# A change to a kernel

A Trainium2 kernel in Tile. Each change is traced through the code before it is run; then its result is given, and at the end why.

## The inputs

From the reference program:

~~~python
D_MODEL = 1024
BATCH = 1
SEQ = 512
DEPTH = 2
GRID_W = 64
CTX_LEN = 256
Q_BLOCK = 128
ROPE_BASE = 10000.0
LN_EPS = 1e-5
RMS_EPS = 1e-6
MLA_HEADS = 8
MLA_Q_RANK = 256
MLA_KV_RANK = 128
MLA_NOPE_DIM = 64
MLA_ROPE_DIM = 32
MLA_V_DIM = 64
MLA_SCALE = (MLA_NOPE_DIM + MLA_ROPE_DIM) ** -0.5
HG_HEADS = 4
HG_KEY_DIM = 128
HG_VAL_DIM = 128
HG_CHUNK = 64
HG_SCALE = HG_KEY_DIM ** -0.5
DIFF_HEADS = 4
DIFF_HEAD_DIM = 64
DIFF_V_DIM = 2 * DIFF_HEAD_DIM
DIFF_SCALE = DIFF_HEAD_DIM ** -0.5
BRANCH_WIDTH = 512
N_BRANCHES = 3
FF_HIDDEN = -(-8 * D_MODEL // (3 * 256)) * 256
DEEPNORM_ALPHA = (2 * DEPTH) ** 0.25
DEEPNORM_BETA = (8 * DEPTH) ** -0.25
IN_SPLITS = (
    MLA_Q_RANK, MLA_KV_RANK, MLA_ROPE_DIM,
    HG_HEADS * HG_KEY_DIM, HG_HEADS * HG_KEY_DIM,
    HG_HEADS * HG_KEY_DIM, HG_HEADS * HG_VAL_DIM,
    HG_HEADS * HG_VAL_DIM,
    DIFF_HEADS * 2 * DIFF_HEAD_DIM, DIFF_HEADS * 2 * DIFF_HEAD_DIM, DIFF_HEADS * DIFF_V_DIM,
)
~~~

The reference program's inputs, by name, type and shape:

~~~text
x: float32 [1, 512, 1024]
c: float32 [1, 1024]
ctx: float32 [1, 256, 1024]
c_ctx: float32 [1024]
w_mod: float32 [2, 1024, 6144]
b_mod: float32 [2, 6144]
w_in: float32 [2, 1024, 4512]
mla_q_norm: float32 [2, 256]
mla_kv_norm: float32 [2, 128]
w_uq: float32 [2, 256, 768]
w_ukv: float32 [2, 128, 1024]
hg_lb_logits: float32 [2, 2, 512]
hg_norm: float32 [2, 128]
diff_lambda: float32 [2, 4, 64]
diff_subln: float32 [2, 128]
w_branch: float32 [2, 3, 512, 1024]
w_gate: float32 [2, 3, 1024, 1024]
b_gate: float32 [2, 3, 1024]
w_o: float32 [2, 1024, 1024]
ln1_g: float32 [2, 1024]
ln1_b: float32 [2, 1024]
w_ff1: float32 [2, 1024, 5632]
w_ff2: float32 [2, 2816, 1024]
ln2_g: float32 [2, 1024]
ln2_b: float32 [2, 1024]
~~~

## The kernel

This version passes the check below. Parts that the changes do not touch are left out, as marked.

~~~python
import math
from contextlib import ExitStack
import numpy as np
import concourse.bass as bass
import concourse.tile as tile
from concourse import mybir
from concourse._compat import with_exitstack
F32 = mybir.dt.float32
F32R = mybir.dt.float32r
U8 = mybir.dt.uint8
AF = mybir.ActivationFunctionType
ALU = mybir.AluOpType
AX = mybir.AxisListType
P = 128
D = 1024
NK = 8
TX, TC, T = 512, 256, 768
XO = TC
DEPTH = 2
# ... lines 20 to 30 left out
XT = [2, 3, 4, 5]
CT = [0, 1]
def mmcost(n):
    return max(n, 250) * 0.000422
def rope_tables(rot):
    rows, gw = TX // 64, 64
# ... lines 37 to 41 left out
def const_arrays():
# ... lines 43 to 48 left out
        same = (i[:, None] // (2 * b)) == (i[None, :] // (2 * b))
# ... lines 50 to 67 left out
    rk = np.zeros((P, 4, 2, 32), np.float32)
# ... lines 69 to 75 left out
    sel = np.zeros((5, 2), np.float32)
    for j in range(2):
        sel[j, j] = sel[2 + j, j] = sel[4, j] = 1.0
    out["k_sel"] = sel
    cv = np.zeros((P, 8), np.float32)
# ... lines 81 to 86 left out
        self.clock, self.eng = clock, eng
# ... lines 88 to 92 left out
class Clock:
    def __init__(self, nc):
        self.nc = nc
        self.at = dict(tensor=0.0, vector=0.0, scalar=0.0, gpsimd=0.0, sync=0.0, dma=0.0)
# ... lines 97 to 107 left out
    def spans(ap):
        dims = [list(d) for d in ap.ap]
        pitch = dims[0][0]
        lo = ap.offset % pitch if pitch > 0 else ap.offset
# ... lines 112 to 120 left out
    def over(self, log, ap, eng=None):
# ... lines 122 to 129 left out
    def ready(self, *aps):
        return max(self.over(self.wrote, ap) for ap in aps)
# ... lines 132 to 135 left out
    def next(self, key, bufs):
        r = self.rings.get(key, ())
        return self.whole(r[-bufs]) if len(r) >= bufs else 0.0
# ... lines 139 to 143 left out
    def note(self, eng, op, a, k):
# ... lines 145 to 147 left out
        n = sizes[0] if eng == "tensor" else max(sizes[:3])
        start = self.at[eng]
        for x in ins:
            start = max(start, self.over(self.wrote, x, eng if eng == "tensor" else None))
# ... lines 152 to 154 left out
        start = max(start, self.over(self.used, outs[0], eng))
        if op == "dma_start":
            self.at[eng] = start + (0.53 if eng == "sync" else 1.1)
            self.at["dma"] = max(self.at["dma"], start + 0.6) + outs[0].size() * 4 / 360e3
            end = self.at["dma"] + 1.4
        else:
            if eng == "tensor":
                slow = op == "transpose" or n < 250 or ins[0].dtype == F32
                c, lat = max(n * (0.00084 if slow else 0.000422), 0.03) * (2 if ins[0].dtype == F32 and op != "transpose" and n < 250 else 1), 0.2
            elif eng == "vector":
                c, lat = 0.065 + n * (0.00052 if op == "tensor_copy" else 0.00065 if op == "tensor_scalar" else 0.00105), 0.15
            elif eng == "scalar":
# ... lines 167 to 170 left out
            self.at[eng] = start + c
            end = start + c + lat
        for o in outs:
            self.mark(self.wrote, o, end, eng)
        for x in ins + outs:
            self.mark(self.used, x, end, eng)
class At:
    def __init__(self, t):
        self.t = t
class Need:
    def __init__(self, tok):
        self.tok = tok
class Job:
    def __init__(self, body, load=None, n=0, eng="vector", cost=0.0):
        self.body, self.load, self.n, self.eng, self.cost = body, load, n, eng, cost
# ... lines 186 to 191 stand in the diff
        self.nc = self.ck = Clock(tc.nc)
        self.cnt = 0
        self.done = set()
        ec = ctx.enter_context
        self.cp = ec(tc.tile_pool(name="const", bufs=1))
        self.wp = ec(tc.tile_pool(name="wp", bufs=2, reuse_waits="tile"))
        self.hp = ec(tc.tile_pool(name="hp", bufs=2, reuse_waits="tile"))
        self.sp = ec(tc.tile_pool(name="sp", bufs=22, reuse_waits="tile"))
        self.smp = ec(tc.tile_pool(name="smp", bufs=16, reuse_waits="tile"))
        self.pp = ec(tc.tile_pool(name="pp", bufs=2, space=bass.MemoryType.PSUM, reuse_waits="tile"))
        self.dp = ec(tc.tile_pool(name="dp", bufs=1, space=bass.MemoryType.DRAM))
        self.kp = self.fp = None
        self.kctx = self.fctx = None
        self.jobs, self.side, self.every, self.tick = [], [], 0, 0
        self.jpos = 0
        self.cur = None
        self.wjobs = []
# ... lines 209 to 215 stand in the diff
        self.cnt += 1
        return f"{s}{self.cnt}"
    def slab(self, dt=F32):
        return self.sp.tile([P, T], dt, tag="s", name=self.nm("s"))
    def k6(self, shape, dt=F32):
        return self.ck.ring("k", 8, self.kp.tile(shape, dt, tag="k", name=self.nm("k")))
    def sm(self, n):
        return self.smp.tile([P, n], F32, tag=f"sm{n}", bufs=12 if n <= 2 else 3, name=self.nm("sm"))
    def bank(self):
        return self.ck.ring("b", 4, self.pp.tile([P, 512], F32, tag="b", bufs=4, name=self.nm("b")))
    def sbank(self):
        return self.ck.ring("S", 2, self.pp.tile([P, 1024], F32, tag="S", bufs=2, name=self.nm("S")))
    def dram(self, shape):
        return self.dp.tile(shape, F32, name=self.nm("d"))
    def ln4(self):
        return self.fp.tile([P, D], F32, tag="ln", bufs=6, name=self.nm("ln"))
    def openF(self):
        self.fctx = ExitStack()
        self.fp = self.fctx.enter_context(self.tc.tile_pool(name=self.nm("F"), bufs=4, reuse_waits="tile"))
    def closeF(self):
        self.fctx.close()
        self.fp = None
    def openM(self):
        self.kctx = ExitStack()
        self.kp = self.kctx.enter_context(self.tc.tile_pool(name=self.nm("M"), bufs=8, reuse_waits="tile"))
# ... lines 241 to 243 left out
    def add(self, job):
        if self.side and job.load is not None and self.every:
            self.tick += 1
            while self.tick >= self.every and self.side:
                self.tick -= self.every
                j = self.side.pop(0)
                self._add(j)
                while self.side and self.side[0].load is None:
                    self._add(self.side.pop(0))
        self._add(job)
    def _add(self, job):
        self.jobs.append(job)
        if job.load is not None:
            job.widx = len(self.wjobs)
            self.wjobs.append(job)
    def flush_side(self):
        while self.side:
            self._add(self.side.pop(0))
# ... lines 262 to 268 stand in the diff
            elif self.rawout[0] < 3:
                pool, j.rk, tag, bufs = self.wp, 0, "wr", 3
            elif j.late and self.fp is not None and self.rawout[1] < 1:
                pool, j.rk, tag, bufs = self.fp, 1, "wrf", 1
            else:
                return
            self.rawout[j.rk] += 1
            j.raw = self.ck.ring(tag, bufs, pool.tile([P, D], F32, tag=tag, bufs=bufs, name=self.nm("wr")))
            j.load(j.raw)
            self.wload += 1
    def split_w(self, hi, lo, raw, eng=None):
        nc = self.nc
        nc.scalar.copy(hi, raw)
        (eng or nc.vector).tensor_tensor(lo, raw, hi.bitcast(F32), ALU.subtract)
    def do_conv(self, upto):
        self.pump()
# ... lines 285 to 292 stand in the diff
            j.hi = self.ck.ring("wh", 3, self.wp.tile([P, D], F32R, tag="wh", bufs=3, name=self.nm("wh")))
            j.lo = self.ck.ring("wl", 3, self.wp.tile([P, D], F32R, tag="wl", bufs=3, name=self.nm("wl")))
            self.split_w(j.hi[:, :j.n], j.lo[:, :j.n], j.raw[:, :j.n], getattr(self.nc, j.eng))
            self.rawout[j.rk] -= 1
            self.wconv += 1
            self.pump()
    def ahead(self, i, n):
        while n and i + 1 < len(self.wjobs):
            i += 1
            n -= self.wjobs[i].conv is None
        return i + 1
    def dstep(self):
        if self.cur is None:
# ... lines 306 to 309 left out
            if job.load is not None:
                self.do_conv(self.ahead(job.widx, 1))
            self.cur = (job, job.body(job), [0], [None], self.jpos - 1)
            self.spent = 0.0
        job, gen, n, need, _ = self.cur
        if need[0] is not None:
            if need[0] not in self.done:
# ... lines 317 to 319 left out
        if self.modq and self.ck.ready(self.modq[0][0]()) <= self.ck.at["tensor"]:
            self.modq.pop(0)[1]()
        if job.load is not None and n[0] == 2 and not job.defer:
            self.do_conv(self.ahead(job.widx, 2))
        try:
            r = next(gen)
# ... lines 326 to 328 left out
        if isinstance(r, Need):
            if r.tok not in self.done:
# ... lines 331 to 335 left out
    def until(self, tok):
        while tok not in self.done:
            c = self.dstep()
            assert c is not None, (tok, self.cur and self.cur[3])
    def weave(self, lgen):
        owed = 0.0
        for r in lgen:
            if isinstance(r, Need):
                self.until(r.tok)
                owed = min(owed, 0.0)
                continue
            if isinstance(r, At):
                while self.ck.at["tensor"] < r.t - 0.1 and self.dstep() is not None:
                    pass
                continue
            owed += r
            while owed > 0.3:
                c = self.dstep()
                if c is None:
                    owed = 0.0
                    break
                owed -= c
    def drain(self):
        while self.jpos < len(self.jobs) or self.cur is not None:
            c = self.dstep()
            assert c is not None, self.cur[3]
    def split(self, hi, lo, src, lo_eng=None):
        nc = self.nc
        nc.scalar.copy(hi, src)
        (lo_eng or nc.vector).tensor_tensor(lo, src, hi.bitcast(F32), ALU.subtract)
# ... lines 366 to 370 left out
    def fm_body(self, nk, rhs, groups, evac, m=P, wofs=0, needs=None):
        def body(job):
            hi = job.hi[:].rearrange("p (k n) -> p k n", k=NK)
            lo = job.lo[:].rearrange("p (k n) -> p k n", k=NK)
            yield from self.fm_groups(lambda k: (hi[:, wofs + k, :m], lo[:, wofs + k, :m]), nk, rhs, groups, evac, m, needs)
        return body
    def fm_groups(self, wt, nk, rhs, groups, evac, m=P, needs=None):
        for gi, (o, n) in enumerate(groups):
            if needs:
                yield Need(needs[gi])
            ps = self.bank()
# ... lines 382 to 387 left out
            evac(ps, o, n)
            yield (6 if nk % 2 == 0 else 3) * mmcost(n)
    def hrhs(self, h):
        hi, lo = h
        return lambda k, o, n: (hi[:, k, o:o + n], lo[:, k, o:o + n])
    def load_fm(self, w, kt):
        def load(raw):
            n = w.shape[1]
            self.nc.sync.dma_start(
                raw[:].rearrange("p (k n) -> p k n", k=NK)[:, :kt, :n], w.rearrange("(k p) n -> p k n", p=P))
        return load
    def setup(self):
# ... lines 400 to 452 stand in the diff
        mv = self.mask[:].rearrange("p a b -> p (a b)")
        for a, b in ((0, 512), (512, NLEV * P)):
            mf = self.slab()
            nc.sync.dma_start(mf[:, :b - a], I["k_mask"][:, a:b])
            nc.vector.tensor_copy(mv[:, a:b], mf[:, :b - a])
        self.rm = cp.tile([P, TX], F32, name="rm")
        nc.sync.dma_start(self.rm[:], I["k_rope_m"])
        self.rk = cp.tile([P, 4, 2, 32], F32, name="rk")
        nc.sync.dma_start(self.rk[:].rearrange("p a b c -> p (a b c)"), I["k_rope_k"])
        cv = self.colv[0]
        lg = cv[:, 29:45].rearrange("p (a d n) -> p a d n", a=2, d=2)
        l0, l1 = lg[:, :, 0], lg[:, :, 1]
        def t8(s):
            return cp.tile([P, 2, 4], F32, name=s)
# ... lines 467 to 481 left out
        for l in range(DEPTH):
            li = 0.8 - 0.6 * math.exp(-0.3 * l)
            dl = self.slab()
            nc.gpsimd.dma_start(dl[:, :256], I["diff_lambda"][l:l + 1].rearrange("o a b -> o (a b)").to_broadcast([P, 256]))
            dv = dl[:, :256].rearrange("p (a b c) -> p a b c", a=2, b=2)
            pr = dl[:, 256:384].rearrange("p (a c) -> p a c", a=2)
            nc.vector.tensor_tensor(pr, dv[:, :, 0], dv[:, :, 1], ALU.mult)
            s2 = self.sm(2)
            nc.vector.tensor_reduce(s2[:], pr, AX.X, ALU.add)
            nc.scalar.activation(s2[:], s2[:], AF.Exp)
            nl = cp.tile([P, 1], F32, name=f"nlam{l}")
            nc.vector.tensor_sub(nl[:], s2[:, 1:2], s2[:, 0:1])
            nc.vector.tensor_scalar(nl[:], nl[:], -li, None, ALU.add)
            self.nlam.append(nl)
# ... lines 496 to 502 stand in the diff
        def post(mr):
            p2 = self.bank()
            if sec in (2, 5):
                nc.tensor.matmul(p2[:2, :], self.sel[:], mr[:5, :512], start=True, stop=True)
                gs = self.slab()
                nc.scalar.copy(gs[:2, :512], p2[:2, :])
                nc.sync.dma_start(self.grow[l][:, 0 if sec == 2 else 1, half * 512:(half + 1) * 512], gs[:2, :512])
            else:
                for q in range(4):
                    nc.tensor.transpose(p2[:, q * 8:q * 8 + 5], mr[:5, q * P:(q + 1) * P], self.ident[:5, :5])
                tv = self.sm(32)
                nc.vector.tensor_copy(tv[:].rearrange("p (q e) -> p q e", q=4)[:, :, :5],
                                      p2[:, :32].rearrange("p (q e) -> p q e", q=4)[:, :, :5])
                t4 = tv[:].rearrange("p (q e) -> p q e", q=4)
                si = {0: 0, 1: 1, 3: 2, 4: 3}[sec]
                dst = self.mc[l][:, si, half * 4:half * 4 + 4, :]
                nc.vector.tensor_tensor(dst, t4[:, :, 0:2], t4[:, :, 2:4], ALU.add)
                nc.vector.tensor_tensor(dst, dst, t4[:, :, 4:5].to_broadcast([P, 4, 2]), ALU.add)
                if si in (1, 3):
                    nc.vector.tensor_scalar(dst, dst, 1.0, None, ALU.add)
            self.done.add(f"mod{l}_{blk}")
        def mk(u):
            w = I["w_mod"][l][u * 256:(u + 1) * 256, blk * 512:(blk + 1) * 512]
            def load(raw):
                nc.sync.dma_start(raw[:].rearrange("p (k n) -> p k n", k=2), w.rearrange("(k p) n -> p k n", p=P))
            def body(job):
                if u == 0:
                    st["ps"] = self.bank()
                    st["mr"] = self.slab()
# ... lines 532 to 549 stand in the diff
        st = {}
        sec, half = blk // 2, blk % 2
        def fin():
            if sec in (2, 5):
                st["gs"] = gs = self.bc()
                nc.sync.dma_start(gs[:2, 512:], I["b_mod"][l:l + 1, blk * 512:(blk + 1) * 512].to_broadcast([2, 512]))
            hi, lo = (self.fp.tile([P, D], F32R, tag="ln", bufs=6, name=self.nm("ln")) for _ in range(2))
            acc = st["acc"]
            self.split(hi[:], lo[:], acc[:])
            st["hl"] = hi, lo
        def post():
            hi, lo = st["hl"]
            ps = self.bank()
            for j, (v, w) in enumerate(((0, hi), (1, hi), (0, lo), (1, lo))):
                nc.tensor.matmul(ps[:2, :], self.e2[:, v, :], w[:, v * 512:(v + 1) * 512], start=(j == 0), stop=(j == 3))
            if sec in (2, 5):
                gs = st["gs"]
                nc.vector.tensor_tensor(gs[:2, :512], ps[:2, :], gs[:2, 512:], ALU.add)
                nc.sync.dma_start(self.grow[l][:, 0 if sec == 2 else 1, half * 512:(half + 1) * 512], gs[:2, :512])
                self.done.add(f"mod{l}_{blk}")
            else:
                st["gs"] = gs = self.bc()
                nc.scalar.copy(gs[:2, :512], ps[:2, :])
        def post2():
            gs = st["gs"]
            p2 = self.bank()
            for q in range(4):
                nc.tensor.transpose(p2[:, q * 2:q * 2 + 2], gs[:2, q * P:(q + 1) * P], self.ident[:2, :2])
            si = {0: 0, 1: 1, 3: 2, 4: 3}[sec]
            dst = self.mc[l][:, si, half * 4:half * 4 + 4, :]
            nc.vector.tensor_tensor(dst, p2[:, :8].rearrange("p (q e) -> p q e", q=4),
                                    self.bmT[l][:, blk * 4:blk * 4 + 4].unsqueeze(2).to_broadcast([P, 4, 2]), ALU.add)
            if si in (1, 3):
                nc.vector.tensor_scalar(dst, dst, 1.0, None, ALU.add)
            self.done.add(f"mod{l}_{blk}")
        def mk(u):
            w = I["w_mod"][l][u * 256:(u + 1) * 256, blk * 512:(blk + 1) * 512]
            def load(raw):
                nc.sync.dma_start(raw[:].rearrange("p (k n) -> p k n", k=2), w.rearrange("(k p) n -> p k n", p=P))
            def conv(job):
                if u == 0:
                    st["acc"] = self.ln4()
                acc = st["acc"]
                for k2 in range(2):
                    rv = job.raw[:, k2 * 512:(k2 + 1) * 512]
                    c0, c1 = (self.cact[:, v * 8 + 2 * u + k2:v * 8 + 2 * u + k2 + 1] for v in range(2))
                    a0, a1 = acc[:, :512], acc[:, 512:]
                    if u == 0 and k2 == 0:
                        nc.vector.tensor_scalar(a0, rv, c0, None, ALU.mult)
                        nc.scalar.activation(a1, rv, AF.Identity, scale=c1)
                    else:
                        nc.vector.scalar_tensor_tensor(a0, rv, c0, a0, ALU.mult, ALU.add)
                        nc.scalar.activation(rv, rv, AF.Identity, scale=c1)
                        nc.gpsimd.tensor_tensor(a1, a1, rv, ALU.add)
            def body(job):
                yield 0.0
                if u == 3:
                    self.modq += [(lambda: st["acc"], fin), (lambda: st["hl"][1], post)]
                    if sec not in (2, 5):
                        self.modq.append((lambda: st["gs"], post2))
            j = Job(body, load, 1024)
            j.conv = conv
            return j
        return [mk(u) for u in range(4)]
    def mod_flush(self):
        def body(job):
# ... lines 616 to 625 stand in the diff
        sh, sc = self.mc[l][:, 2 * which], self.mc[l][:, 2 * which + 1]
        if ln is None:
            self.ab[key] = (sc, sh)
            return
        g = self.colv[ln[0]][:, ln[1]:ln[1] + 8].unsqueeze(2).to_broadcast([P, NK, 2])
        b = self.colv[ln[0]][:, ln[1] + 8:ln[1] + 16].unsqueeze(2).to_broadcast([P, NK, 2])
        A, B = (self.cp.tile([P, NK, 2], F32, name=self.nm("ab")) for _ in range(2))
        nc.vector.tensor_tensor(A[:], sc, g, ALU.mult)
        nc.vector.tensor_tensor(B[:], sc, b, ALU.mult)
        nc.vector.tensor_tensor(B[:], B[:], sh, ALU.add)
# ... lines 636 to 673 stand in the diff
        isx = t in XT
        c0 = 0 if (isx or l == 0) else 256
        h = self.h
        ts = slice(t * P, (t + 1) * P)
        yield At(max(self.ck.ready(h[1][:, :, ts]), self.ck.next("S", 2)))
        sp = self.sbank()
        for k in range(NK):
            wh, wl = self.b1w[k]
            self.mm3(sp[:, c0:416], h[0][:, k, ts], h[1][:, k, ts], wh[:, c0:416], wl[:, c0:416], k == 0, k == NK - 1)
        if not first:
            yield At(max(self.ck.ready(self.b1q[0][3]), self.ck.next("b", 4)))
            self.b1_post()
        cn = self.slab()
        ss, v = self.sm(2), self.sm(2)
        if c0 == 0:
            nc.scalar.activation(cn[:, 0:256], sp[:, 0:256], AF.Square, accum_out=ss[:, 0:1])
        else:
            nc.vector.memset(ss[:, 0:1], 1.0)
        nc.scalar.activation(cn[:, 256:384], sp[:, 256:384], AF.Square, accum_out=ss[:, 1:2])
        nc.vector.tensor_tensor(v[:], ss[:], self.vec[:, 0:2], ALU.mult)
        nc.vector.tensor_scalar(v[:], v[:], RMS_EPS, None, ALU.add)
        rs = self.sm(2)
        nc.gpsimd.tensor_tensor(rs[:], v[:], self.mhalf[:, 0:2], ALU.pow)
        if isx:
            ti = t - 2
            nc.vector.tensor_tensor(cn[:, 384:416], sp[:, 384:416], self.rk[:, ti, 0], ALU.mult)
            nc.vector.tensor_tensor(cn[:, 416:432], sp[:, 400:416], self.rk[:, ti, 1, 0:16], ALU.mult)
            nc.vector.tensor_tensor(cn[:, 432:448], sp[:, 384:400], self.rk[:, ti, 1, 16:32], ALU.mult)
            nc.vector.tensor_add(cn[:, 384:416], cn[:, 384:416], cn[:, 416:448])
        else:
            nc.vector.tensor_copy(cn[:, 384:416], sp[:, 384:416])
        if c0 == 0:
            nc.scalar.activation(cn[:, 0:256], sp[:, 0:256], AF.Identity, scale=rs[:, 0:1])
        nc.vector.tensor_scalar(cn[:, 256:384], sp[:, 256:384], rs[:, 1:2], None, ALU.mult)
        self.b1q.append((l, t, c0, cn))
    def b1_post(self):
        nc = self.nc
        l, t, c0, cn = self.b1q.pop(0)
        ps = self.bank()
# ... lines 713 to 717 left out
        cv = self.colv[l]
# ... lines 719 to 724 left out
    def b1_finish(self, l):
# ... lines 726 to 729 left out
        for j in range(3):
            hi, lo = self.slab(F32R), self.slab(F32R)
# ... lines 732 to 736 left out
    def uq_jobs(self, l):
        nc, I = self.nc, self.I
# ... lines 739 to 741 left out
        for half in range(2):
            w = I["w_uq"][l][:, half * 384:(half + 1) * 384]
            def load(raw, w=w):
                rv = raw[:].rearrange("p (k h n) -> p k h n", k=2, h=4)
# ... lines 746 to 750 left out
            def body(job, half=half):
                yield Need(f"cq{l}")
                hi = job.hi[:].rearrange("p (k h n) -> p k h n", k=2, h=4)
                lo = job.lo[:].rearrange("p (k h n) -> p k h n", k=2, h=4)
# ... lines 755 to 772 left out
        def load(raw):
            w = I["w_ukv"][l].rearrange("p (h a n) -> p a h n", h=8, a=2)
            rv = raw[:].rearrange("p (a h n) -> p a h n", a=2, h=8)
            for a in range(2):
                nc.sync.dma_start(rv[:, a], w[:, a])
        def body(job):
# ... lines 779 to 808 left out
    def win_jobs(self, l, names):
        nc = self.nc
        offs = dict(hq=O_HQ, ff=O_FF, fb=O_FB, hi=O_HI, hg=O_HG, dq=O_DQ, dk=O_DK, dv=O_DV)
        for nmj, j in names:
# ... lines 813 to 817 left out
            def body(job, nmj=nmj, j=j, groups=groups, park=park, ctxn=ctxn):
# ... lines 819 to 829 left out
    def mla(self, l):
        nc, ck = self.nc, self.ck
# ... lines 832 to 834 left out
        self.cr = None
        tiles = []
# ... lines 837 to 844 left out
        def prep_load(h):
            raw, rk = self.slab(), self.slab()
# ... lines 847 to 850 left out
        def prep(h):
            raw, rk = st.pop(("raw", h))
# ... lines 853 to 857 left out
        def sA(i):
            h, t, nkc = tiles[i]
            q, k = st["q", h], kt[h % 2]
            S = SS[i % 2]
# ... lines 862 to 865 left out
        def sB(i):
            h, t, nkc = tiles[i]
            S = SS[i % 2]
            n = nkc * P
            mx, sm, pr = self.sm(1), self.sm(1), self.slab()
# ... lines 871 to 873 left out
        def sB2(i):
            h, t, nkc = tiles[i]
            n = nkc * P
            pr, sm = st.pop(("E", i))
# ... lines 878 to 881 left out
        def sC(i, part):
# ... lines 883 to 897 left out
            dh, dl = ph[:, cs[0]:cs[0] + m, qo:qo + P], pl[:, cs[0]:cs[0] + m, qo:qo + P]
# ... lines 899 to 956 left out
    def diff(self, l):
        nc, ck = self.nc, self.ck
        o0 = 0 if l == 0 else XO
        tiles = []
# ... lines 961 to 974 left out
        def prep_qk(h):
            rq, rqs, rk, rks, rv = st["raw", h]
# ... lines 977 to 981 left out
            lo, hi = slice(0, 64), slice(64, 128)
# ... lines 983 to 1004 left out
        def sA(i, mp):
            h, t, nkc = tiles[i]
            qab, kab, ql = st["qk", h]
            S = SS[mp]
# ... lines 1009 to 1014 left out
        def sB(i, mp):
            h, t, nkc = tiles[i]
            S = SS[mp]
            n = nkc * P
            mx, sm, pr = self.sm(1), self.sm(1), self.slab()
# ... lines 1020 to 1091 left out
        for _ in prep_qk(0):
# ... lines 1093 to 1135 left out
    def hgrn(self, l):
        nc, ck = self.nc, self.ck
# ... lines 1138 to 1147 left out
        def gen(h):
            r = st.pop(("raw", h))
            KK, QQ, TT = self.k6([P, 2, T]), self.k6([P, 2, T]), self.k6([P, 2, T])
# ... lines 1151 to 1165 left out
            sg = self.slab()
# ... lines 1167 to 1173 left out
                    nc.tensor.transpose(ps[:, j * P:(j + 1) * P], r["hi"][:, (gg + j) * P:(gg + j + 1) * P], self.ident[:])
# ... lines 1175 to 1195 left out
            for lv in range(NLEV):
# ... lines 1197 to 1214 left out
                if lv % 2 == 0:
                    dst = spare[:, :2 * nb]
                else:
                    dst = TT[:].rearrange("p d n -> p (d n)")[:, :2 * nb]
# ... lines 1219 to 1249 left out
            order = [[0, 1, 2, 3, 4, 5], [1, 0, 5, 4, 3, 2]]
            kvp = {}
            for s0, s1 in ((0, 2), (2, 4), (4, 5)):
# ... lines 1253 to 1262 left out
                for step in range(s0, s1):
                    for d in range(2):
                        c, nx = order[d][step], order[d][step + 1]
                        dst = Ss[d][:, nx * P:(nx + 1) * P]
# ... lines 1267 to 1310 left out
    def merge_jobs(self, l, br, seq):
        nc, I = self.nc, self.I
# ... lines 1313 to 1316 left out
        def yprep():
            st["y"] = []
            for j in range(4):
                raw = self.slab()
# ... lines 1321 to 1327 left out
        for o in range(8):
            def gate(job, o=o):
                sg = self.slab()
# ... lines 1331 to 1337 left out
            def bran(job, o=o):
                sg = st.pop(("sg", o))
# ... lines 1340 to 1356 left out
                else:
                    hi, lo = self.slab(F32R), self.slab(F32R)
# ... lines 1359 to 1370 left out
    def sweep_jobs(self, key, w, nk, tiles, lhs, use_s, needs=()):
# ... lines 1372 to 1374 left out
        for k in range(nk):
            def load(raw, k=k):
                nc.sync.dma_start(raw[:], w[k * P:(k + 1) * P, :])
            def body(job, k=k):
# ... lines 1379 to 1404 left out
    def bc(self):
        return self.fp.tile([P, D], F32, tag="bc", bufs=3, name=self.nm("bc"))
# ... lines 1407 to 1456 left out
    def ff1_jobs(self, l):
        nc, I = self.nc, self.I
# ... lines 1459 to 1463 left out
        for j in range(NFF):
# ... lines 1465 to 1476 left out
            def up(job, j=j, st=st):
# ... lines 1478 to 1481 left out
                if "late" in st:
                    job.defer = True
                    yield from self.fm_body(NK, self.hrhs2, groups[:1], evac)(job)
                    yield from st["late"]
                    yield from self.fm_body(NK, self.hrhs2, groups[1:], evac)(job)
                else:
                    yield from self.fm_body(NK, self.hrhs2, groups, evac)(job)
                if j == NFF - 1:
                    self.done.add(f"act{l}")
            w = I["w_ff1"][l]
            self.add(Job(gate, self.load_fm(w[:, j * P:(j + 1) * P], NK), 1024))
            self.add(Job(up, self.load_fm(w[:, FF + j * P:FF + (j + 1) * P], NK), 1024))
    def hrhs2(self, k, o, n):
        return self.h2[0][:, k, o:o + n], self.h2[1][:, k, o:o + n]
    def act_split(self, k, o, n):
        key = (o, n)
        def get(kk):
            d = self.actp.setdefault(key, {})
            if kk < NFF and kk not in d:
                hi = self.fp.tile([P, TX], F32R, tag="ac", bufs=4, name=self.nm("ac"))
                lo = self.fp.tile([P, TX], F32R, tag="ac", bufs=4, name=self.nm("ac"))
                self.split(hi[:, :n], lo[:, :n], self.act[kk][:, o:o + n], self.nc.vector)
                d[kk] = (hi, lo)
            return d.get(kk)
        r = get(k)
        get(k + 1)
        self.actp[key].pop(k)
        sh = lambda ts: slice(ts.start - o, ts.stop - o)
        return (lambda ts: r[0][:, sh(ts)]), (lambda ts: r[1][:, sh(ts)])
def build(ctx, tc, I, out):
    nc = tc.nc
    K = Kern(ctx, tc, I, out)
    K.acc, K.actp, K.mpark, K.m = {}, {}, {}, {}
    res = {}
    for t in range(6):
# ... lines 1517 to 1541 stand in the diff
    nhg = [(a, j) for j in range(4) for a in ("ff", "fb", "hq", "hi", "hg")]
    with tc.manual_schedule():
# ... lines 1544 to 1559 stand in the diff
            K.openM()
            if l == 0:
                K.uq_jobs(l)
                K.win_jobs(l, ndiff[3:])
            if l == 0:
                K.side, K.every = sum([K.mod_block(0, b) for b in range(4, 12)], []) + K.mod_flush(), 1
            K.win_jobs(l, nhg)
            e1 = len(K.jobs)
            K.merge_jobs(l, 0, 0)
            K.merge_jobs(l, 2, 1)
            e2 = len(K.jobs)
            K.merge_jobs(l, 1, 2)
            K.flush_side()
            sets = [("wa", XT[:2])] + ([("wb", XT[2:]), ("wc", CT)] if full else [("wb", XT[2:3]), ("wc", XT[3:])])
            ml = lambda k: ((lambda ts: K.m[k][0][:, ts]), (lambda ts: K.m[k][1][:, ts]))
            prev = None
            for i, (nm_, tl) in enumerate(sets):
                K.sweep_jobs(f"{nm_}{l}", I["w_o"][l], NK, tl, ml, [1, 1], [f"ev_{prev}"] if prev else [])
                prev = f"{nm_}{l}"
            K.flush_side()
            def lm(l=l):
                yield from K.mla(l)
                yield from K.diff(l)
                yield from K.hgrn(l)
            K.weave(lm())
            K.until(f"m{l}_2")
# ... lines 1586 to 1589 left out
            x1d = {t: K.dram([P, D]) for t in order}
            x2d = {t: K.dram([P, D]) for t in order}
# ... lines 1592 to 1608 left out
            def ln1(l=l):
# ... lines 1610 to 1614 left out
                for nm_, tl in sets:
                    key = f"{nm_}{l}"
# ... lines 1617 to 1676 left out
            res = x2d
# ... lines 1678 to 1682 left out
_INS = ["x", "c", "ctx", "c_ctx", "w_mod", "b_mod", "w_in", "mla_q_norm", "mla_kv_norm", "w_uq", "w_ukv", "hg_lb_logits",
        "hg_norm", "diff_lambda", "diff_subln", "w_branch", "w_gate", "b_gate", "w_o", "ln1_g", "ln1_b", "w_ff1", "w_ff2",
        "ln2_g", "ln2_b"]
def kernel(**inputs):
# ... lines 1687 to 1690 left out
    src = {n: np.ascontiguousarray(inputs[n]) for n in _INS}
    src.update(const_arrays())
    for name, a in src.items():
        arrays[f"in_{name}_dram"] = a
        aps[name] = nc.dram_tensor(f"in_{name}_dram", a.shape, mybir.dt.from_np(a.dtype), kind="ExternalInput").ap()
# ... lines 1696 to 1700 left out
~~~

## The check

Each version is built for the chip and then run in the instruction-level simulator with its race detector on. The run must end, and the outputs must be finite and agree with the reference within bounds. A version can fail by a data race, a semaphore race, a deadlock, NaN or inf, wrong values, a read of memory that it has not written, or a refusal by the build. The simulator fills memory that was never written with NaN and refuses most reads of bytes that still belong to an earlier tile. Tile gives a tile its slot at its first write; tiles of one tag take their slots in the order in which the code first writes them, while other ready work may be reordered; a deadlock over slots is found when the kernel is built. The race detector takes semaphore waits and drains, with what follows from them, as order. Queue order serves between TensorE's matmuls and transposes, except in the row-tile case below; on another engine it does not order a compute instruction's write after an earlier compute instruction's read, whatever the distance. It also counts as data races, when nothing orders them, two engines on one PSUM bank and 32-partition quadrant, reads included; two matmuls from different row tiles of one tiling mode into one bank and quadrant; and two Pool instructions in which different Q7 cores both read or both write the same 16 partitions, the cores being counted from each operand's start partition. A wait on an engine's compute instruction covers its earlier compute instructions. Most reads of SBUF or PSUM bytes last written under another tensor's name are refused, padding included.

## Change 1, to the kernel above

~~~diff
--- before.py
+++ after.py
@@ -186,6 +186,7 @@
         self.raw = self.hi = self.lo = None
         self.defer = self.late = False
         self.conv = None
+        self.hold = False
 class Kern:
     def __init__(self, ctx, tc, I, out):
         self.ctx, self.tc, self.I, self.out = ctx, tc, I, out
@@ -209,7 +210,6 @@
         self.wload = self.wconv = 0
         self.rawout = [0, 0, 0]
         self.loflip = 0
-        self.modpost = None
         self.modq = []
         self.b1q = []
     def nm(self, s):
@@ -262,7 +262,7 @@
     def pump(self):
         while self.wload < len(self.wjobs):
             j = self.wjobs[self.wload]
-            if j.conv is not None:
+            if j.conv is not None and not j.hold:
                 if self.rawout[2] == 2:
                     return
                 pool, j.rk, tag, bufs = self.fp, 2, "ln", 6
@@ -285,8 +285,11 @@
         while self.wconv < min(upto, len(self.wjobs)):
             j = self.wjobs[self.wconv]
             if j.conv is not None:
+                if j.raw is None:
+                    return
                 j.conv(j)
-                self.rawout[j.rk] -= 1
+                if not j.hold:
+                    self.rawout[j.rk] -= 1
                 self.wconv += 1
                 self.pump()
                 continue
@@ -400,53 +403,66 @@
         nc, I, cp = self.nc, self.I, self.cp
         self.ident = cp.tile([P, P], F32, name="ident")
         nc.sync.dma_start(self.ident[:], I["k_ident"])
-        self.vec = cp.tile([P, 8], F32, name="vec")
-        nc.sync.dma_start(self.vec[:], I["k_vec"])
-        self.sel = cp.tile([5, 2], F32, name="sel")
-        nc.sync.dma_start(self.sel[:], I["k_sel"])
+        rows = self.slab()
+        nc.sync.dma_start(rows[0:8, :P], I["c"].rearrange("o (n p) -> (o n) p", p=P))
+        nc.sync.dma_start(rows[8:16, :P], I["c_ctx"].rearrange("(n p) -> n p", p=P))
+        ps = self.bank()
+        nc.tensor.transpose(ps[:, :16], rows[:16, :P], self.ident[:16, :16])
+        sg = self.sm(16)
+        nc.scalar.activation(sg[:], ps[:, :16], AF.Sigmoid)
+        ca = self.cact = cp.tile([P, 16], F32, name="cact")
+        nc.vector.tensor_mul(ca[:], ps[:, :16], sg[:])
+        self.mc = [cp.tile([P, 4, NK, 2], F32, name=f"mc{l}") for l in range(DEPTH)]
         self.ab = {}
-        self.mhalf = cp.tile([P, 8], F32, name="mhalf")
-        nc.vector.memset(self.mhalf[:], -0.5)
-        self.colv, self.mc, self.bmT = [], [], []
-        for l in range(DEPTH):
-            rows = self.slab()
-            nc.sync.dma_start(rows[0:2, :P], I["mla_q_norm"][l].rearrange("(n p) -> n p", p=P))
-            nc.sync.dma_start(rows[2:3, :P], I["mla_kv_norm"][l:l + 1])
-            nc.sync.dma_start(rows[3:4, :P], I["hg_norm"][l:l + 1])
-            nc.sync.dma_start(rows[4:5, :P], I["diff_subln"][l:l + 1])
-            nc.sync.dma_start(rows[5:29, :P], I["b_gate"][l].rearrange("b (n p) -> (b n) p", p=P))
-            nc.sync.dma_start(rows[29:45, :P], I["hg_lb_logits"].rearrange("a d (n p) -> (a d n) p", p=P))
-            nc.sync.dma_start(rows[45:53, :P], I["c"].rearrange("o (n p) -> (o n) p", p=P))
-            nc.sync.dma_start(rows[53:61, :P], I["c_ctx"].rearrange("(n p) -> n p", p=P))
-            for j, nm_ in enumerate(("ln1_g", "ln1_b", "ln2_g", "ln2_b")):
-                nc.sync.dma_start(rows[61 + 8 * j:69 + 8 * j, :P], I[nm_][l:l + 1].rearrange("o (n p) -> (o n) p", p=P))
-            ps = self.bank()
-            nc.tensor.transpose(ps[:, :93], rows[:93, :P], self.ident[:93, :93])
-            nc.sync.dma_start(rows[:48, P:2 * P], I["b_mod"][l].rearrange("(n p) -> n p", p=P))
-            nc.tensor.transpose(ps[:, 128:176], rows[:48, P:2 * P], self.ident[:48, :48])
-            bm = cp.tile([P, 48], F32, name=f"bmT{l}")
-            nc.vector.tensor_copy(bm[:], ps[:, 128:176])
-            self.bmT.append(bm)
-            cv = cp.tile([P, 96], F32, name=f"colv{l}")
-            nc.vector.tensor_copy(cv[:, :93], ps[:, :93])
-            self.colv.append(cv)
-            self.mc.append(cp.tile([P, 4, NK, 2], F32, name=f"mc{l}"))
-        cv = self.colv[0]
-        sg = self.sm(16)
-        nc.scalar.activation(sg[:], cv[:, 45:61], AF.Sigmoid)
-        ca = self.cact = cp.tile([P, 16], F32, name="cact")
-        nc.vector.tensor_mul(ca[:], cv[:, 45:61], sg[:])
         self.c4 = cp.tile([P, NK, 4], F32R, name="c4")
         cav = ca[:].rearrange("p (a k) -> p k a", a=2)
         nc.scalar.copy(self.c4[:, :, 0:2], cav)
         nc.vector.tensor_tensor(self.c4[:, :, 2:4], cav, self.c4[:, :, 0:2].bitcast(F32), ALU.subtract)
+        self.grow = [self.dram([2, 2, D]) for _ in range(DEPTH)]
+    def setup_rows(self):
+        nc, I, cp = self.nc, self.I, self.cp
+        dma = nc.gpsimd.dma_start
+        self.vec = cp.tile([P, 8], F32, name="vec")
+        dma(self.vec[:], I["k_vec"])
+        self.sel = cp.tile([5, 2], F32, name="sel")
+        dma(self.sel[:], I["k_sel"])
+        self.rows = []
+        for l in range(DEPTH):
+            rows = self.slab()
+            dma(rows[0:2, :P], I["mla_q_norm"][l].rearrange("(n p) -> n p", p=P))
+            dma(rows[2:3, :P], I["mla_kv_norm"][l:l + 1])
+            dma(rows[3:4, :P], I["hg_norm"][l:l + 1])
+            dma(rows[4:5, :P], I["diff_subln"][l:l + 1])
+            dma(rows[5:29, :P], I["b_gate"][l].rearrange("b (n p) -> (b n) p", p=P))
+            dma(rows[29:45, :P], I["hg_lb_logits"].rearrange("a d (n p) -> (a d n) p", p=P))
+            for j, nm_ in enumerate(("ln1_g", "ln1_b", "ln2_g", "ln2_b")):
+                dma(rows[61 + 8 * j:69 + 8 * j, :P], I[nm_][l:l + 1].rearrange("o (n p) -> (o n) p", p=P))
+            dma(rows[45:61, :P], I["b_mod"][l, 0:2048].rearrange("(n p) -> n p", p=P))
+            dma(rows[:48, P:2 * P], I["b_mod"][l].rearrange("(n p) -> n p", p=P))
+            self.rows.append(rows)
+    def setup_cols(self):
+        nc, cp = self.nc, self.cp
+        self.mhalf = cp.tile([P, 8], F32, name="mhalf")
+        nc.vector.memset(self.mhalf[:], -0.5)
+        self.colv, self.bmT = [], []
+        for l in range(DEPTH):
+            rows = self.rows[l]
+            ps = self.bank()
+            nc.tensor.transpose(ps[:, :93], rows[:93, :P], self.ident[:93, :93])
+            nc.tensor.transpose(ps[:, 128:176], rows[:48, P:2 * P], self.ident[:48, :48])
+            cv = cp.tile([P, 96], F32, name=f"colv{l}")
+            nc.vector.tensor_copy(cv[:, :93], ps[:, :93])
+            self.colv.append(cv)
+            bm = cp.tile([P, 48], F32, name=f"bmT{l}")
+            nc.vector.tensor_copy(bm[:], ps[:, 128:176])
+            self.bmT.append(bm)
+        self.rows = None
         e2 = self.sm(4)
         nc.vector.memset(e2[:], 0.0)
         nc.vector.memset(e2[:, 0:1], 1.0)
         nc.vector.memset(e2[:, 3:4], 1.0)
         self.e2 = cp.tile([P, 2, 2], F32R, name="e2")
         nc.scalar.copy(self.e2[:].rearrange("p a b -> p (a b)"), e2[:])
-        self.grow = [self.dram([2, 2, D]) for _ in range(DEPTH)]
     def setup_late(self):
         nc, I, cp = self.nc, self.I, self.cp
         self.mask = cp.tile([P, NLEV, P], U8, name="mask")
@@ -496,7 +512,7 @@
             sg = cp.tile([P, 1], F32, name=f"subg{l}")
             nc.vector.tensor_scalar(sg[:], self.colv[l][:, 4:5], 1.0 - li, None, ALU.mult)
             self.subg.append(sg)
-    def mod_block(self, l, blk):
+    def mod_block(self, l, blk, direct=False):
         nc, I = self.nc, self.I
         st = {}
         sec, half = blk // 2, blk % 2
@@ -532,18 +548,25 @@
                     nc.sync.dma_start(st["mr"][4:5, :512], I["b_mod"][l:l + 1, blk * 512:(blk + 1) * 512])
                 ps, mr = st["ps"], st["mr"]
                 for k2 in range(2):
+                    if job.conv is not None:
+                        nc.tensor.matmul(ps[:2, :], self.cact[:].rearrange("p (a k) -> p k a", a=2)[:, 2 * u + k2, :],
+                                         job.raw[:, k2 * 512:(k2 + 1) * 512], start=False, stop=False)
+                        continue
                     for wi, wt in enumerate((job.hi, job.lo)):
                         nc.tensor.matmul(ps[:4, :], self.c4[:, 2 * u + k2, :], wt[:, k2 * 512:(k2 + 1) * 512],
                                          start=(u == 0 and k2 == 0 and wi == 0), stop=(u == 3 and k2 == 1 and wi == 1))
+                if job.conv is not None:
+                    self.rawout[job.rk] -= 1
                 yield 0.87
-                if u == 0 and self.modpost is not None:
-                    self.modpost()
-                    self.modpost = None
-                    yield 0.8
                 if u == 3:
                     nc.scalar.copy(mr[:4, :512], ps[:4, :])
-                    self.modpost = lambda: post(mr)
-            return Job(body, load, 1024, cost=0.87)
+                    self.modq.append((lambda: mr[:4], lambda: post(mr)))
+            j = Job(body, load, 1024)
+            if direct:
+                j.late = True
+                if u in (1, 2):
+                    j.conv, j.hold = (lambda j: None), True
+            return j
         return [mk(u) for u in range(4)]
     def mod_block_v(self, l, blk):
         nc, I = self.nc, self.I
@@ -616,10 +639,7 @@
             while self.modq:
                 self.modq.pop(0)[1]()
                 yield 0.4
-            if self.modpost is not None:
-                self.modpost()
-                self.modpost = None
-            yield 0.8
+            yield 0.1
         return [Job(body)]
     def affine(self, key, l, which, ln):
         nc = self.nc
@@ -636,38 +656,42 @@
         self.ab[key] = (A[:], B[:])
     def mod_tile(self, key, t, xo, h):
         nc = self.nc
+        hx = self.ln4()
+        for g in range(2):
+            yield from self.mod_half(key, t, xo, h, g, hx[:, g * 512:(g + 1) * 512], nc.scalar)
+    def mod_half(self, key, t, xo, h, g, hx, eng):
+        nc = self.nc
         cx = 0 if t in XT else 1
         A, B = self.ab[key]
-        hx = self.ln4()
-        for g in range(2):
-            yield At(max(self.ck.ready(xo), self.ck.next("b", 4)))
-            ps = self.bank()
-            for q in range(4):
-                k = 4 * g + q
-                nc.tensor.transpose(ps[:, q * P:(q + 1) * P], xo[:, k * P:(k + 1) * P], self.ident[:])
-            for q in range(4):
-                k = 4 * g + q
-                dst, src = hx[:, k * P:(k + 1) * P], ps[:, q * P:(q + 1) * P]
+        yield At(max(self.ck.ready(xo), self.ck.next("b", 4)))
+        ps = self.bank()
+        for q in range(4):
+            k = 4 * g + q
+            nc.tensor.transpose(ps[:, q * P:(q + 1) * P], xo[:, k * P:(k + 1) * P], self.ident[:])
+        for q in range(4):
+            k = 4 * g + q
+            dst, src = hx[:, q * P:(q + 1) * P], ps[:, q * P:(q + 1) * P]
+            if eng is nc.scalar:
                 nc.scalar.activation(dst, src, AF.Identity, scale=A[:, k, cx:cx + 1], bias=B[:, k, cx:cx + 1])
-            yield At(self.ck.ready(hx))
-            hv = hx[:, g * 512:(g + 1) * 512].rearrange("p (k n) -> p k n", k=4)
-            dh = h[0][:, 4 * g:4 * g + 4, t * P:(t + 1) * P]
-            dl = h[1][:, 4 * g:4 * g + 4, t * P:(t + 1) * P]
-            nc.scalar.copy(dh, hv)
-            nc.vector.tensor_tensor(dl, hv, dh.bitcast(F32), ALU.subtract)
+            else:
+                nc.vector.tensor_scalar(dst, src, A[:, k, cx:cx + 1], B[:, k, cx:cx + 1], ALU.mult, ALU.add)
+        yield At(self.ck.ready(hx))
+        hv = hx.rearrange("p (k n) -> p k n", k=4)
+        dh = h[0][:, 4 * g:4 * g + 4, t * P:(t + 1) * P]
+        dl = h[1][:, 4 * g:4 * g + 4, t * P:(t + 1) * P]
+        nc.scalar.copy(dh, hv)
+        nc.vector.tensor_tensor(dl, hv, dh.bitcast(F32), ALU.subtract)
     def new_h(self):
         return [self.hp.tile([P, NK, T], F32R, tag="h", name=self.nm("h")) for _ in range(2)]
-    def b1_weights(self, l):
-        nc = self.nc
-        self.b1w = []
-        for u in range(4):
-            raw = self.ln4()
-            rv = raw[:, :832].rearrange("p (k n) -> p k n", k=2)
-            nc.sync.dma_start(rv, self.I["w_in"][l][u * 256:(u + 1) * 256, 0:416].rearrange("(k p) n -> p k n", p=P))
-            for k in range(2):
-                hi, lo = self.slab(F32R), self.slab(F32R)
-                self.split_w(hi[:, :416], lo[:, :416], rv[:, k, :])
-                self.b1w.append((hi, lo))
+    def b1_load(self, l, u, dma):
+        raw = self.bc()
+        dma(raw[:, :832].rearrange("p (k n) -> p k n", k=2), self.I["w_in"][l][u * 256:(u + 1) * 256, 0:416].rearrange("(k p) n -> p k n", p=P))
+        return raw
+    def b1_conv(self, raw):
+        for k in range(2):
+            hi, lo = self.slab(F32R), self.slab(F32R)
+            self.split_w(hi[:, :416], lo[:, :416], raw[:, k * 416:(k + 1) * 416])
+            self.b1w.append((hi, lo))
     def b1_tile(self, l, t):
         nc = self.nc
         first = not self.b1q
@@ -1517,25 +1541,36 @@
         res[t] = I["ctx"][0, t * P:(t + 1) * P] if t < 2 else I["x"][0, (t - 2) * P:(t - 1) * P]
     order = XT + CT
     def entry(l):
-        K.b1_weights(l)
+        K.b1w = []
         K.cr = [K.slab() for _ in range(4)]
-    def start0():
-        xin = {}
-        for t in order[:4]:
-            xin[t] = K.ln4()
-            nc.sync.dma_start(xin[t][:], res[t])
-        entry(0)
-        for i, t in enumerate(order + [None]):
-            if t is not None:
-                if t not in xin:
-                    xin[t] = K.ln4()
-                    nc.sync.dma_start(xin[t][:], res[t])
-                yield from K.mod_tile("in0", t, xin.pop(t), K.h)
-                if t == XT[-1]:
-                    K.done.add("hx0")
-            if i:
-                yield from K.b1_tile(0, order[i - 1])
+        raws = [K.b1_load(l, u, nc.sync.dma_start) for u in range(3)]
+        for u in range(4):
+            K.b1_conv(raws[u])
+            if u == 0:
+                raws.append(K.b1_load(l, 3, nc.sync.dma_start))
+    def start0(xin, raws):
+        K.b1w = []
+        for g in range(2):
+            for blk in ((2, 0), (3, 1))[g]:
+                yield Need(f"mod0_{blk}")
+            for i, t in enumerate(XT):
+                hx = K.fp.tile([P, TX], F32, tag="ac", bufs=4, name=K.nm("ac"))
+                yield from K.mod_half("in0", t, xin[t], K.h, g, hx[:], (K.nc.scalar, K.nc.vector)[i % 2])
+                if i < 2:
+                    yield At(K.ck.ready(raws[0]))
+                    K.b1_conv(raws.pop(0))
+            if g == 0:
+                K.setup_cols()
+                K.setup_late()
+                K.cr = [K.slab() for _ in range(4)]
+        K.done.add("hx0")
+        yield from K.b1_tile(0, XT[0])
+        for i, t in enumerate(CT):
+            yield from K.mod_tile("in0", t, xin[t], K.h)
+            yield from K.b1_tile(0, XT[1 + i])
         K.done.add("hc0")
+        for t in XT[3:] + CT:
+            yield from K.b1_tile(0, t)
         K.b1w = None
         yield from K.b1_finish(0)
     ndiff = [(a, j) for j in range(4) for a in ("dq", "dk", "dv")]
@@ -1544,16 +1579,23 @@
         K.openF()
         K.setup()
         for blk in (2, 0, 3, 1):
-            for j in K.mod_block(0, blk):
+            for j in K.mod_block(0, blk, True):
                 K.add(j)
         K.add(K.mod_flush()[0])
         K.h = K.new_h()
         K.win = {}
         K.win_jobs(0, ndiff[:3])
-        K.until("mod0_1")
-        K.setup_late()
+        K.pump()
+        K.setup_rows()
+        xin = {}
+        for t in order:
+            xin[t] = K.ln4()
+            K.nc.scalar.dma_start(xin[t][:], res[t])
+        raws = [K.b1_load(0, u, K.nc.scalar.dma_start) for u in range(3)]
         K.affine("in0", 0, 0, None)
-        K.weave(start0())
+        K.until("mod0_0")
+        raws.append(K.b1_load(0, 3, nc.sync.dma_start))
+        K.weave(start0(xin, raws))
         for l in range(DEPTH):
             full = l == 0
             K.closeF()
~~~

### Trace

1. The diff, in its order.
- `Job.hold` is added and `modpost` is removed in favour of `modq`.
- `pump`: held jobs take `wr` (3 slots) or `wrf` (1), not `ln`.
- `do_conv`: returns if a conv job has no raw; a held job keeps its `rawout` count.
- `setup` is cut into `setup`, `setup_rows` (gpsimd DMAs, 2 slabs) and `setup_cols`.
- `mod_block(direct)`: u=1,2 multiply raw fp32 weights into `ps[:2]`.
- `mod_half` is split from `mod_tile`; `b1_load` uses `bc` (3 slots), `b1_conv` uses slabs.
- `entry`, `start0` and the main sequence are reordered; `xin` takes six `ln` tiles.

2. Does the mixed accumulation give the right sum? u=0 writes `ps[:4]` with start on its first matmul; u=1,2 write `ps[:2]` with `start=False`; u=3 writes `ps[:4]` and stops. The Trainium skill's PSUM page says the written bit is one per quadrant and column, cleared by a first matmul. All 512 columns are set by u=0, so rows 0 and 1 add. Rows 0,1 hold the c-high part and rows 2,3 the c-low part. The held jobs use the full fp32 `cact` with raw, so their whole term belongs in rows 0,1. `post` adds `t4[:, :, 0:2]`, `2:4` and the bias row. The sum is complete.

3. Are the operands legal? `cact` viewed `p (a k) -> p k a` gives `[128, 2]` with step 8, fp32; raw is fp32, 512 columns, one bank. K is 128 in both kinds of matmul, so no second row tile arises. Closed.

4. Can the raw buffers lock up? The 16 mod jobs are numbered 0 to 15.
- `K.pump()` loads 0,1,2 into `wr` and 3 into `wrf`.
- Job 0: `ahead(0,1)` skips the two held jobs and returns 4. Converting 0 frees a `wr` and loads 4. Jobs 1,2 count as converted. Converting 3 frees `wrf`, which takes 5.
- At job 0's second step 4 is converted and 6 loaded. Body 1 lowers `rawout[0]`, and its second step loads 7. Body 2 lowers it, and its second step loads 8; job 3's second step converts 7.
- Job 4 needs 5,6,7, all loaded; converting 7 loads 9. Job 4's second step converts 8 and loads 10. Body 5 frees `wrf`, which takes 11, and job 6 loads 12.
- Job 7 converts 11 and loads 13; job 8 needs 9,10,11, converts 12 and loads 14. Job 9 loads 15, job 10 loads 16, and job 11 converts 15 and loads 17. Job 12 needs 13,14,15.
No raw is None when it is used, and a slot is rewritten only after its reader was issued. Closed by `self.rawout[job.rk] -= 1` in the body.

5. Does every post run? `self.modq.append((lambda: mr[:4], lambda: post(mr)))` is popped in `dstep` or emptied in `mod_flush`, which precedes the `win` jobs. `mr` is local to each body call, so the lambdas bind the right slab. `until("mod0_0")` and the Needs for blocks 3 and 1 end at the latest in the flush. The Need-blocked part of `dstep` is left out, but no mod body yields a Need.

6. Who writes the moved names before the first read?
- `ident`, `cact`, `c4`, `mc`, `grow`: `setup`, before any job.
- `vec`, `sel`, `rows`: `setup_rows`. Rows 0–44, 45–60 (filler from `b_mod`) and 61–92 cover all 93 transposed rows; `rows[:48, P:2 * P]` is written too.
- `mhalf`, `colv`, `bmT`, `e2`: `setup_cols`, after g=0, ahead of `setup_late` and of every `b1_tile`. `hx0` is added only afterwards.
- Do blocks 2,0,3,1 read `sel`? They are sections 0 and 1, and `post` uses `sel` only for 2 and 5.
Columns 45–60 of `colv` no longer hold c; the printed readers of c take `cact`.

7. Does `mod_half` read its scales in time? g=0 uses k 0–3, from blocks 2 (sc) and 0 (sh); g=1 uses k 4–7 from 3 and 1. The Needs name exactly these. `tensor_scalar` on VectorE reads one PSUM tensor and two fp32 `[P,1]` scalars, which is allowed. If `eng is nc.scalar` were false because a wrapper is rebuilt, the else branch still computes `src*A+B`. In `mod_tile`, `hx[:, g * 512:(g + 1) * 512]` gives the half its own 512 columns. Closed.

8. `ln`: six slots, all taken by `xin`. The CT `mod_tile` asks for a seventh, but by then both halves of all XT tiles were transposed, so four are releasable. `ac` has four slots and each `hx` is read before the next is written. Slabs: 8 for `b1w`, 4 for `cr`, 2 rows, a few for `mr`, `cn` and setup; well under 22.

9. `bc`: three slots, filled by `raws` 0–2 from the scalar queue. Then `raws.append(K.b1_load(0, 3, nc.sync.dma_start))` is a fourth first write, before any `b1_conv` was issued. Is this a cycle? The sync DMA must wait until `b1_conv(raws[0])` has read its slot. Later sync loads may stand behind it.

10. Follow that wait. `until("mod0_0")` ends after job 7, with loads through at least 13 issued before the fourth load. Between it and the first `b1_conv` lies one `mod_half`, whose At waits are filled with job steps. Jobs 9 and 10 multiply raws already loaded. `b1_conv(raws[0])` depends on the scalar-queue load, free slabs and earlier scalar and vector work. Nothing there is seen to wait on the blocked sync queue, so the wait resolves if other engines proceed past it. How `manual_schedule` treats a slot whose release is issued later is not shown; a builder demanding releases in text order would deadlock.

11. `entry(l)` loads three into `bc`, converts u=0, then loads the fourth, which fits if the three slots are otherwise releasable. Its call site and some of the other `bc` users are left out. Before, four `ln` tiles carried this; a broadcast row still live there would be a second slot risk.

12. Tile order in `start0`: `b1_tile` runs XT[0], XT[1], XT[2], XT[3], then CT, each after its h is written; `b1q` is a FIFO. `hc0` comes after both CT `mod_tile` calls. F-pool growth in this phase is `ln` 24, `bc` 12, `ac` 8 and `wrf` 4 KiB = 48 KiB, the same as the M pool's eight 6 KiB tiles.

13. Values, initialisation and PSUM accumulation close. The riskiest access is the fourth `bc` load; it is satisfied by `K.b1_conv(raws.pop(0))` after the first `mod_half`, which depends on nothing behind it. The forecast is a pass, with a slot deadlock as the main alternative.

Verdict before the run: it passes the check (chance of passing: 66 in 100).

### Result

The version deadlocked.

~~~text
DeadlockException: Deadlock detected!
Tile bc67_286 (needed by I-287, InstDMACopy from kernel.py::688) is waiting for a slot of tag 'bc' of pool 'F1' (bufs=3); all of that tag's slots are held by bc24_153, bc25_155, bc26_157.
If the tiles on a line above must be live at the same time, raise bufs= for their tag or give some of them another tag.
  line 1739, in kernel: with tile.TileContext(nc) as tc:
~~~

## Trying a fix

Step 9 asks about this fourth first write and step 10 names text order as the danger: bc67_286 is that load, and bc24_153, bc25_155 and bc26_157 are `raws` 0 to 2. The load has to follow the first `b1_conv` in the code.

~~~diff
--- before.py
+++ after.py
@@ -1560,4 +1560,6 @@
                     yield At(K.ck.ready(raws[0]))
                     K.b1_conv(raws.pop(0))
+                    if g == 0 and i == 0:
+                        raws.append(K.b1_load(0, 3, nc.sync.dma_start))
             if g == 0:
                 K.setup_cols()
@@ -1595,5 +1597,4 @@
         K.affine("in0", 0, 0, None)
         K.until("mod0_0")
-        raws.append(K.b1_load(0, 3, nc.sync.dma_start))
         K.weave(start0(xin, raws))
         for l in range(DEPTH):
~~~

After the first `b1_conv` all reads of `raws` 0 are issued, so a `bc` slot can be released before the fourth load. The list then holds 1, 2, 3, the order that the remaining three conversions need, and never more than three tiles are live. `entry` already loads after its first conversion. No tile is added. The main risk is a second fault behind this one, in slabs, `ln` slots or the parts left out. Chance of passing: 70 in 100.

The patched version passed the check.

The run confirms the order of the first conversion and the fourth load; the patched version was not run on a chip. The patch cures the fault for the check and adds no further order. It gives up only the fourth load's place ahead of `start0`. The load still goes through the plain `nc` of `build`, not `K.nc`, so the modelled clock likely misses it; `entry` does the same. That concerns only the model's pacing.

## Why change 1 failed

The deciding rule fits the message and the two runs: under `tc.manual_schedule()`, a first write beyond a tag's `bufs` holds up everything written after it on its queue, so the last read of one of its holders must not wait on that work; writing that read ahead of it avoids this. That other engines can run on past it does not help when the read itself waits on work behind it.

Before the change, `b1_weights` wrote each load directly ahead of its own two `split_w` calls. The last reads of a raw tile therefore stood close behind its load, whatever the number of slots.

On a chip. The build stops while the instructions are being ordered, so no program exists and nothing reaches a chip.

The trace in hindsight. Step 9 had the place and the count: "a fourth first write, before any `b1_conv` was issued". Step 10 went wrong with "so the wait resolves if other engines proceed past it", which assumed without support that nothing ahead of the later scalar and vector reads waits on the blocked sync queue. Step 13 repeated the error: "depends on nothing behind it" holds for data, but the slabs of `b1_conv` take their slots after job 12's `mr` slab, whose first write is a sync DMA behind the load.

The printed lines already gave the warning: the block runs under `tc.manual_schedule()`, and `entry` converts u=0 before it loads u=3 from the same three-slot tag.

Step 11's worry about another live `bc` tile in `entry` is no shown fault; the patched version leaves `entry` as it is and passes. The job numbering of step 4, 0 to 15, is right. Step 8 miscounted the slabs, which did not decide the run: `b1_conv` takes a `hi` and a `lo` slab for each of two `k`, and four calls make 16 slabs for `b1w`, not 8. With the four of `cr` that is 20 of 22 before any `cn`, so "well under 22" is false.

To carry over. When loads are moved ahead of their conversions under `tc.manual_schedule()`, count the first writes of each tag in code order, and require, for every first write that finds all `bufs` slots held, that the last use of one of the tiles holding them is written ahead of it or waits on nothing written after it on its queue.
